# A change to a kernel

A Trainium2 kernel in raw Bass. Each change is traced through the code before it is run; then its result is given, and at the end why.

## The inputs

From the reference program:

~~~python
D_MODEL = 1024
BATCH = 1
SEQ = 512
DEPTH = 2
GRID_W = 64
CTX_LEN = 256
N_MIXERS = 2
RMS_EPS = 1e-6
RW_HEAD = 64
RW_WIDTH = D_MODEL
RW_HEADS = RW_WIDTH // RW_HEAD
W_LORA = 64
A_LORA = 64
RW_IN_COLS = 4 * RW_WIDTH + 2 * (W_LORA + A_LORA)
RW_MIX_COLS = 3 * RW_WIDTH + 2 * (W_LORA + A_LORA)
GN_EPS = 64e-5
DA_HEADS = 8
DA_HEAD = 64
DA_VHEAD = 2 * DA_HEAD
DA_QW = DA_HEADS * 2 * DA_HEAD
DA_VW = DA_HEADS * DA_VHEAD
DA_GW = DA_VW
DA_IN_COLS = 2 * DA_QW + DA_VW + DA_GW
SUBLN_EPS = 1e-5
ROPE_THETA = 10000.0
ROPE_FREQS = DA_HEAD // 4
Q_BLOCK = 128
N_A = (DEPTH + 1) // 2
N_B = DEPTH // 2
HEAD_DIM = 64
N_HEADS_MOBA = 6
N_HEADS_DIL = 6
N_HEADS_MEM = 4
D_MOBA = N_HEADS_MOBA * HEAD_DIM
D_DIL = N_HEADS_DIL * HEAD_DIM
D_MEM = N_HEADS_MEM * HEAD_DIM
D_MIX = D_MOBA + D_DIL + D_MEM
D_IN = 4 * D_MOBA + 4 * D_DIL + 2 * D_MEM
N_MEM = 256
MOBA_BLOCK = 256
MOBA_TOPK = 3
MOBA_Q_CHUNK = 32
DIL_PATTERNS = ((128, 1), (512, 4), (2048, 16))
EPS = 1e-6
def setup_inputs(seed=0):
    out = dict(first_inputs(seed))
    for name, value in second_inputs(seed + 1).items():
        if name != "x":
            out[name + "_2"] = value
    return out
def setup_inputs(seed=0):
    import zlib
    import numpy as np
    out = dict(_drawn_inputs(seed))
    spreads = {}
    factors = {'norm_g': 6.221,
     'rw_w2': 8.0,
     'rw_a0': 7.242,
     'rw_a2': 7.408,
     'rw_gn_g': 45.395,
     'rw_gn_b': 42.481,
     'da_qn': 8.0,
     'da_kn': 8.0,
     'da_lam': 8.0,
     'da_subln': 64.0,
     'mem_2': 2.775,
     'norm_g_2': 8.0,
     'mem_norm_g_2': 25.204,
     'qk_g_2': 8.0}
    for name, (base, spread) in spreads.items():
        noise = np.random.default_rng([zlib.crc32(name.encode()), seed]).standard_normal(out[name].shape)
        drawn = base * np.exp(spread * noise) if base else spread * noise
        out[name] = jnp.asarray(drawn.astype(out[name].dtype))
    for name, factor in factors.items():
        out[name] = (out[name] * factor).astype(out[name].dtype)
    return out
~~~

## The kernel

This version passes the check below. Parts that the changes do not touch are left out, as marked.

~~~python
from collections import Counter, namedtuple
from contextlib import ExitStack
import math
import numpy as np
import concourse.bass as bass
from concourse import mybir
ALU = mybir.AluOpType
ACT = mybir.ActivationFunctionType
F32 = mybir.dt.float32
F32R = mybir.dt.float32r
AX = mybir.AxisListType
NCTX, NLAT, NT = 256, 512, 768
# ... lines 13 to 24 left out
_n = 0
for _name, _w in (("ident", 128), ("ones", 128), ("blk", 128), ("eps", 8)):
# ... lines 27 to 33 stand in the diff
NBC = 2176
def constants():
    f = np.float32
    con = np.zeros((128, NCON), f)
    con[:, 0:128] = np.eye(128)
# ... lines 39 to 42 left out
    rc = np.zeros((128, NRC), f)
# ... lines 44 to 46 left out
    rc[:, 512:576] = np.tile(np.eye(64), (2, 1))
    masks = []
    for d in range(2):
# ... lines 50 to 53 left out
        lv = []
        for l in range(6):
            w = 1 << l
            b = (s // (2 * w)) == (q // (2 * w))
# ... lines 58 to 65 stand in the diff
                rc[:, o:o + 64] = np.tile(masks[d][z], (2, 1))
    ac = np.zeros((128, NAC), f)
# ... lines 68 to 73 left out
        ax, half, fr = c // 32, (c // 16) % 2, c % 16
# ... lines 75 to 83 left out
        half, fr = c // 32, c % 32
# ... lines 85 to 96 left out
NAMES = (
# ... lines 98 to 107 left out
    "scan_in0 scan_in1 s_zero s_set "
    "pp_mm pp_a pp_v pr_a pr_v pr_p iv_mm0 iv_a0 iv_v0 iv_mm1 iv_a1 iv_v1 ch_mm ch_s ch_o "
# ... lines 110 to 115 left out
def pace(*gens):
    left = [[0, n, g] for g, n in gens]
    while left:
        x = min(left, key=lambda x: (x[0] + 1) / x[1])
        x[0] += 1
        try:
            next(x[2])
        except StopIteration:
            left.remove(x)
def run(gen):
    for _ in gen:
        pass
def some(gen, n):
    for _ in range(n):
# ... lines 130 to 134 left out
class Place:
    def __init__(self, nc, ctx, T):
        self.nc, self.ctx, self.T = nc, ctx, T
        self.s = Signals(*[ctx.enter_context(nc.semaphore(n)) for n in NAMES])
        self.at = Counter()
        self.psum = ctx.enter_context(nc.psum_tensor("ps", [128, 8, 512], F32))
# ... lines 141 to 146 left out
        self.ident, self.ones, self.blk = self.C("ident"), self.C("ones"), self.C("blk")
        self.eps = {v: self.C("eps", k, 1) for k, v in enumerate((1e-6, 1e-5, 64e-5, 1e-12))}
        self.table = [""]
    def sb(self, c, name, cols, dtype=F32):
        return c.enter_context(self.nc.sbuf_tensor(name, [128] + list(cols), dtype))
# ... lines 152 to 165 left out
class Weights:
    def __init__(self, K, c, name, plan):
        self.K, self.plan = K, plan
# ... lines 169 to 175 left out
        for _, k in plan:
            self.first.append(p)
# ... lines 178 to 187 left out
    def split_hi(self, e, n):
        if n < len(self.plan):
# ... lines 190 to 192 left out
            e.activation(self.hi[:, n % 2], self.raw[:, n % 3], ACT.Copy).then_inc(self.K.s.w_hi, 1)
# ... lines 194 to 198 left out
def product_pe(K, e, W, n, x, cols, banks, free, ready=None):
# ... lines 200 to 202 left out
    for j, (a, b) in enumerate(cols):
        free(j)
        z = K.psum[:, banks[j], 0:b - a]
# ... lines 206 to 222 left out
class Rstd:
    def __init__(self, K, name, times, sums=True):
        self.K = K
# ... lines 226 to 235 left out
    def pe(self, e, i, m, lhs, sq):
        e.matmul(m, lhs, sq, start=True, stop=True).then_inc(self.ss, 1)
# ... lines 238 to 244 left out
    def dve_half(self, e, i, m, M, eps, n):
        e.wait_ge(self.ln, self.v0 + i + 1)
        e.tensor_scalar(M, m, 0.5 / n, 0.5 * eps, ALU.mult, ALU.add).then_inc(self.m, 1)
    def pool(self, e, i, M, r):
# ... lines 249 to 251 left out
        e.tensor_tensor(M, M, r, ALU.mult).then_inc(self.p, 1)
        e.wait_ge(self.p, 2 * v - 1)
        e.tensor_tensor(M, M, r, ALU.mult).then_inc(self.p, 1)
    def dve_last(self, e, i, M, r):
        e.wait_ge(self.p, 2 * (self.v0 + i + 1))
        e.scalar_tensor_tensor(out=r, in0=M, scalar=1.5, in1=r, op0=ALU.subtract, op1=ALU.mult,
# ... lines 258 to 266 left out
class Norm:
    def __init__(self, K, c, name, tag, x, W, streams, A, B, hT, n, own, banks, like=None):
        s = K.s
        self.K, self.x, self.W, self.streams, self.A, self.B, self.hT, self.n, self.own = (
            K, x, W, streams, A, B, hT, n, own)
# ... lines 272 to 283 left out
        self.cols, self.banks = spans(W), banks
# ... lines 285 to 289 left out
    def pe_sum(self, e, k):
        e.wait_ge(self.sq, self.sq0 + k + 1)
        for j, (a, b) in enumerate(self.cols):
            m = e.matmul(self.K.psum[:, self.banks[j], 0:b - a], self.K.ones, self.rows[k % self.n][:, a:b],
                         start=k == 0, stop=k == 7)
        m.then_inc(self.ss, 1)
    def sums(self, j):
        a, b = self.cols[j]
        return self.K.psum[:, self.banks[j], 0:b - a], self.R[:, a:b], self.rows[-1][:, a:b]
# ... lines 299 to 309 left out
    def act_tail(self, e):
        e.wait_ge(self.ss, self.ss0 + 8)
        for j in range(len(self.cols)):
            m, r, _ = self.sums(j)
# ... lines 314 to 318 left out
        for k in range(9):
            if k:
# ... lines 321 to 324 left out
                e.activation(self.hT[0][:, k - 1, 0:self.W], self.place(k - 1), ACT.Copy).then_inc(self.hi, 1)
# ... lines 326 to 331 left out
    def dve_tail(self, e):
        for j in range(len(self.cols)):
            m, r, M = self.sums(j)
            self.rs.dve_half(e, j, m, M, 1e-6, 1024.0)
        for j in range(len(self.cols)):
            m, r, M = self.sums(j)
            self.rs.dve_last(e, j, M, r)
        e.wait_ge(self.rs.r, self.rs.done(len(self.cols) - 1))
        for k in range(10):
            if k < 8:
# ... lines 342 to 344 left out
                for a, b, s in self.streams:
                    i = e.scalar_tensor_tensor(out=r[:, a:b], in0=self.x[:, k, a:b], scalar=self.A(k, s),
# ... lines 347 to 351 left out
    def pool_tail(self, e):
        for j in range(len(self.cols)):
            m, r, M = self.sums(j)
            self.rs.pool(e, j, M, r)
# ... lines 356 to 359 left out
class Modulation:
    def __init__(self, K, layer, ring, mrow):
        self.K, self.layer, self.ring, self.mrow = K, layer, ring, mrow
# ... lines 363 to 365 left out
        self.mm0, self.row0, self.tr0, self.out0 = (K.count("mod_" + w, k) for w, k in (
            ("mm", 24), ("row", 6), ("tr", 6), ("out", 8)))
# ... lines 368 to 373 left out
        K, c, kk = self.K, i // 4, i % 4
# ... lines 375 to 382 left out
    def act_row(self, e, c):
# ... lines 384 to 386 left out
        e.activation(self.mrow[0:2, c % 2, :], self.K.psum[0:2, c % 2, :], ACT.Copy).then_inc(self.K.s.mod_row, 1)
    def pe_turn(self, e, c):
        K = self.K
# ... lines 390 to 392 left out
        for m in range(4):
            i = e.matmul(K.psum[:, 2 + c % 2, 2 * m:2 * m + 2], self.mrow[0:2, c % 2, 128 * m:128 * m + 128],
                         K.ident[0:2, 0:2], start=True, stop=True)
        i.then_inc(K.s.mod_tr, 1)
    def dve_out(self, e, c):
        K = self.K
# ... lines 399 to 403 left out
    def dve_end(self, e):
        K, AB = self.K, self.K.AB[:, self.layer]
# ... lines 406 to 412 left out
class Mix:
    def __init__(self, K, c):
        self.K, T = K, K.T
# ... lines 416 to 423 left out
        A = lambda k, s: K.AB[:, 0, k, s:s + 1]
# ... lines 425 to 444 left out
        K = self.K
# ... lines 446 to 450 left out
    def act_mix(self, e, n, m, mucol, dst):
        K, s, i = self.K, self.K.s, m % 2
        pad = self.pads[i]
        self.W.split_hi(e, n + 1)
        def sink(j, a, b):
# ... lines 456 to 461 left out
            e.activation(pad[:, a + o:b + o], K.psum[:, (2 * n + j) % 4, 0:b - a], ACT.Copy).then_inc(s.evac_a, 1)
# ... lines 463 to 466 left out
        for (a, b), o in zip(self.cols, (0, 1)):
            e.activation(dst[:, a:b], pad[:, a + o + 1:b + o + 1], ACT.Copy,
                         scale=self.omu[:, 0, mucol:mucol + 1]).then_inc(s.mix_own, 1)
    def dve_mix(self, e, n, m, mucol, dst):
        K, s, i = self.K, self.K.s, m % 2
# ... lines 472 to 494 left out
        K, s = self.K, self.K.s
# ... lines 496 to 515 left out
        K, s = self.K, self.K.s
# ... lines 517 to 540 left out
        K, s, S7 = self.K, self.K.s, self.s7[gp % 2]
# ... lines 542 to 563 left out
        K, s, u = self.K, self.K.s, gp % 2
# ... lines 565 to 602 left out
        K, s, u = self.K, self.K.s, gp % 2
# ... lines 604 to 619 left out
        K, s = self.K, self.K.s
# ... lines 621 to 630 left out
        K, s = self.K, self.K.s
# ... lines 632 to 641 left out
        K, s = self.K, self.K.s
# ... lines 643 to 648 left out
        K, s = self.K, self.K.s
# ... lines 650 to 654 left out
    def together(self, project, post, decays):
        run(project(0))
        dg = decays()
        for gp in range(8):
            if gp < 7:
                fill = [(some(dg, 6), 6)] if gp == 1 else []
                pace((post(gp), 7), (project(gp + 1), 12), *fill)
            else:
                pace((post(gp), 7), (dg, 6))
    def sp(self, e):
        K = self.K
# ... lines 666 to 675 left out
        K, s = self.K, self.K.s
# ... lines 677 to 691 left out
        K, s = self.K, self.K.s
# ... lines 693 to 711 left out
        K, s = self.K, self.K.s
# ... lines 713 to 743 left out
TILES = [(r, c) for r in range(2) for c in range(2)]
QUADS = [(a, b) for a in range(2) for b in range(2)]
def half(x):
    return slice(64 * x, 64 * x + 64)
def blk64(i):
    return slice(64 * i, 64 * i + 64)
class Scan:
    def __init__(self, K, c):
        self.K = K
        s = K.s
        self.rc = K.sb(c, "rc", [NRC])
# ... lines 755 to 758 left out
        self.inv = K.sb(c, "pinv", [2, 2, 128])
        self.be, self.ka = (K.sb(c, n, [2, 2, 2, 64]) for n in ("be", "ka"))
# ... lines 761 to 770 stand in the diff
        self.QG, self.H = K.sb(c, "QG", [2, 2, 2, 256]), K.sb(c, "H", [2, 2, 256])
        self.S = K.sb(c, "S", [2, 4, 64])
# ... lines 773 to 776 left out
        self.rs = Rstd(K, "ra", 16, False)
# ... lines 778 to 785 stand in the diff
        for u in range(-1, 26):
            if u < 24:
                self.pp_use[u] = len(self.use)
                for z, sem in enumerate((s.pp_a, s.pp_a, s.pp_v, s.pp_v, s.pp_v, s.pp_a, s.pp_a)):
                    if z == 5 and u < 23:
                        self.cum_use[u + 1] = len(self.use)
                    if (u >= 0 or z == 5) and (u < 23 or z != 5):
                        n[sem] += 1
                        self.use.append((sem, n[sem]))
            for gp in self.read_with(u):
                self.ro_use[gp] = len(self.use)
                n[s.pp_v] += 1
                self.use.append((s.pp_v, n[s.pp_v]))
                self.use.append((s.ra_m, self.rs.done(2 * gp + 1)))
# ... lines 800 to 818 left out
        K, s, w, g = self.K, self.K.s, u % 2, u // 6
# ... lines 820 to 843 left out
    def pe_cum(self, e, u):
        K, s = self.K, self.K.s
        self.fetched(e, u)
        self.free(e, self.cum_use[u])
        for d, p in QUADS:
# ... lines 849 to 851 left out
    def pe_prepare(self, e, u):
        K, s, ps, w = self.K, self.K.s, self.K.psum, u % 3
        i = self.pp_use[u]
        A, R = self.arrays(u)
# ... lines 856 to 858 left out
        for z, src in ((0, self.ka), (1, self.be)):
            for d, c in QUADS:
                m = e.transpose(ps[:, z, 128 * (2 * d + c):128 * (2 * d + c) + 128], src[:, d, c], K.ident)
# ... lines 862 to 864 left out
        for d, c in QUADS:
            e.transpose(ps[:, 0, 128 * (2 * d + c):128 * (2 * d + c) + 128], v[:, d, c], K.ident)
        e.wait_ge(s.pr_v, 2 * u + 2)
        for d, p in QUADS:
            m = e.transpose(ps[:, 1, 128 * (2 * d + p):128 * (2 * d + p) + 128], A[:, p, d, :], K.ident)
# ... lines 870 to 882 stand in the diff
        for d, c in QUADS:
            for j, p in TILES:
                out = ps[half(p), j, :].rearrange("x (a b) -> x a b", a=2)[:, :, blk64(2 * d + c)]
                m = e.matmul(out, self.ka[half(j), d, c, p, :], self.ARI[half(j), u % 4, p, 0:2, blk64(2 * d + c)], start=True,
# ... lines 887 to 890 left out
        for d, c in QUADS:
            for j, p in TILES:
                m = e.matmul(ps[half(p), j, blk64(2 * d + c)], self.be[half(j), d, c, p, :],
                             R[half(j), p, d, blk64(c)], start=True, stop=True)
# ... lines 895 to 900 left out
        for d, j in QUADS:
            for p, c in TILES:
                m = e.matmul(ps[half(c), p, blk64(2 * d + j)], self.LK[half(p), w, j, blk64(2 * d + c)],
# ... lines 904 to 908 left out
    def act_cum(self, e, u):
        K, s, ps, w, i = self.K, self.K.s, self.K.psum, u % 3, self.cum_use[u]
# ... lines 911 to 917 stand in the diff
        e.wait_ge(s.pp_mm, i + 1)
# ... lines 919 to 921 left out
        e.activation(order(A), cum[:, :, :, 1, :], ACT.Exp).then_inc(s.pp_a, 1)
    def dve_cum(self, e, u):
        s, w = self.K.s, u % 3
        A, R = self.arrays(u)
# ... lines 926 to 928 left out
        e.tensor_tensor(order(A), order(A), self.stream(u, 3), ALU.mult).then_inc(s.pr_v, 1)
        e.wait_ge(s.pr_p, 3 * u + 1)
        e.tensor_tensor(order(R), order(R), self.stream(u, 2), ALU.mult).then_inc(s.pr_v, 1)
    def pool_cum(self, e, u):
# ... lines 933 to 945 left out
        for i, dst in ((0, self.be), (1, self.ka)):
# ... lines 947 to 950 left out
    def act_prepare(self, e, u):
        s, ps, w, i = self.K.s, self.K.psum, u % 3, self.pp_use[u]
# ... lines 953 to 959 stand in the diff
        e.wait_ge(s.pp_mm, i + 2)
        e.activation(flat(self.vax[:, w, 0:2]), both, ACT.Copy).then_inc(s.pp_a, 1)
# ... lines 962 to 969 left out
        e.activation(self.vax[:, w, 2].rearrange("x (d p) j t -> x p d (j t)", d=2),
                     ps[:, 0:2, 0:256].rearrange("x p (d n) -> x p d n", d=2), ACT.Copy).then_inc(s.pp_a, 1)
        yield
    def dve_prepare(self, e, u):
        s, ps, w, i = self.K.s, self.K.psum, u % 3, self.pp_use[u]
        twice = lambda m: m.unsqueeze(1).to_broadcast([128, 2, m.shape[-1]])
        yield
        yield
# ... lines 978 to 986 stand in the diff
        yield
        e.wait_ge(s.pp_mm, i + 5)
        e.copy_predicated(self.bkl[:, w, 0].rearrange("x q j t -> x j q t"),
                          self.mB.rearrange("x (q t) -> x q t", t=64).unsqueeze(1).to_broadcast([128, 2, 4, 64]),
                          ps[:, 0:2, 0:256].rearrange("x j (q t) -> x j q t", t=64)).then_inc(s.pp_v, 1)
# ... lines 992 to 1000 left out
            yield
# ... lines 1002 to 1072 stand in the diff
                m = e.matmul(ps[half(p), x + c, 128 * (2 * d + j):128 * (2 * d + j) + 128],
                             self.E6[half(c), j, blk64(2 * d + p)],
                             self.vax[half(c), w, 1:3, 2 * d + p, j, :],
# ... lines 1076 to 1082 stand in the diff
                m = e.matmul(out, self.W[half(p), c, 128 * (2 * d + j):128 * (2 * d + j) + 64],
# ... lines 1084 to 1090 stand in the diff
                e.matmul(ps[half(j), x + p, q], self.bkl[half(p), w, 1, 2 * d + c, j, :], self.vax[half(p), w, 0, 2 * d + c, j, :], start=True,
                         stop=False)
            for p, j in TILES:
                W2 = self.W[half(p), c, 128 * (2 * d + j) + 64:128 * (2 * d + j) + 128]
                e.matmul(ps[half(j), x + p, q], self.bkl[half(p), w, 2, 2 * d + c, j, :], W2, start=False, stop=True)
            for p, j in TILES:
                e.matmul(ps[half(j), x + p, blk64(4 + 2 * d + c)], self.vax[half(p), w, 0, 2 * d + c, j, :],
                         self.LK[half(p), w, j, blk64(4 + 2 * d + c)], start=True, stop=False)
            for p, j in TILES:
                W2 = self.W[half(p), c, 128 * (2 * d + j) + 64:128 * (2 * d + j) + 128]
                m = e.matmul(ps[half(j), x + p, blk64(4 + 2 * d + c)], W2, self.bkl[half(p), w, 0, 2 * d + c, j, :], start=False,
                             stop=True)
        m.then_inc(mm, 1)
        yield
    def act_invert(self, e, u):
        s, ps = self.K.s, self.K.psum
# ... lines 1107 to 1129 stand in the diff
        for d in range(2):
            if self.first(u, d):
# ... lines 1132 to 1134 left out
                m = e.activation(self.group(u)[:, :, 128 * n:128 * n + 128], banks[:, :, 256 + 128 * d:384 + 128 * d],
                                 ACT.Copy)
        m.then_inc(a, 1)
        yield
    def dve_invert(self, e, u):
        s, ps, w = self.K.s, self.K.psum, u % 3
# ... lines 1141 to 1170 stand in the diff
            o = self.group(u)[:, :, 128 * n:128 * n + 128]
            m = e.tensor_tensor(o, o, banks[:, :, 256 + 128 * d:384 + 128 * d], ALU.add)
        if later:
            m.then_inc(v, 1)
        else:
# ... lines 1176 to 1190 stand in the diff
            if z:
                e.wait_ge(s.ch_s, z)
# ... lines 1193 to 1199 left out
            for p, d in QUADS:
                c = h if d == 0 else 1 - h
                for j in range(2):
                    e.matmul(ps[half(j), 6 + j, blk64(2 * p + d)], G[half(j), p, blk64(2 * d + c)],
                             S[half(j), sc, 2 * p + d, :], start=False, stop=(p, d) == (1, 1))
            low = 0 if self.tile(u, 0) < self.tile(u, 1) else 1
            for p, d in QUADS:
                c = h if d == 0 else 1 - h
                for j in range(2):
                    m = e.matmul(ps[half(j), 6 + j, blk64(4 + 2 * (d ^ low) + p)], S[half(j), sc, 2 * p + d, :],
                                 Q[half(j), p, blk64(2 * d + c)], start=True, stop=True)
            m.then_inc(s.ch_mm, 1)
            yield
    def dve_chain(self, e, u):
        s, ps, S = self.K.s, self.K.psum, self.S
        o = self.group(u).rearrange("x p (q t) -> x q p t", t=64)
        for h in range(2):
# ... lines 1217 to 1219 left out
            for j in range(2):
                pc = self.pcs[half(j), u % 5].rearrange("x p d c -> x p (d c)")[:, :, self.at_step(h)]
                m = e.tensor_tensor(S[half(j), 1 - sc].rearrange("x (p d) v -> x p d v", p=2),
                                    ps[half(j), 6 + j, 0:256].rearrange("x (p d v) -> x p d v", p=2, d=2),
                                    pc.unsqueeze(3).to_broadcast([64, 2, 2, 64]), ALU.mult)
# ... lines 1225 to 1232 stand in the diff
                                    ALU.add)
            m.then_inc(s.ch_o, 1)
# ... lines 1235 to 1239 left out
    def none_chain(self, e, u):
        for _ in range(2):
# ... lines 1242 to 1245 left out
        K, s = self.K, self.K.s
# ... lines 1247 to 1263 left out
        K, s = self.K, self.K.s
# ... lines 1265 to 1281 left out
    def dve_readout(self, e, gp):
        K, s = self.K, self.K.s
# ... lines 1284 to 1291 left out
        m.then_inc(s.pp_v, 1)
# ... lines 1293 to 1305 left out
        K, s = self.K, self.K.s
# ... lines 1307 to 1325 left out
    def together(self, cum, prepare, invert, chain, readout):
        def prepared(u):
            if u < 24:
                yield from prepare(u)
            for gp in self.read_with(u):
                yield from readout(gp)
        inverts = {}
        def inverse(u, n):
            if u not in inverts:
                inverts[u] = invert(u)
# ... lines 1336 to 1349 stand in the diff
        run(prepared(24))
        run(prepared(25))
    def sp(self, e):
        K = self.K
# ... lines 1354 to 1374 left out
    def pool(self, e):
        s = self.K.s
# ... lines 1377 to 1388 stand in the diff
        self.together(lambda u: self.pool_cum(e, u), lambda u: self.pool_prepare(e, u), lambda u: self.none_invert(e, u),
                      lambda u: self.none_chain(e, u), lambda gp: self.pool_readout(e, gp))
        e.wait_ge(s.y_out0, 128)
class Mid:
    def __init__(self, K, c, W, hT, ring, mrow):
        self.K, self.W = K, W
# ... lines 1395 to 1398 left out
        A = lambda k, s: K.AB[:, 1, k, s:s + 1]
        B = lambda k, s: K.modc[:, 1, k, s:s + 1]
        self.norm = Norm(K, c, "nx", "1", self.x, NT, [(0, 256, 1), (256, 768, 0)], A, B, hT, 2, True, (4, 5))
# ... lines 1402 to 1404 left out
        K = self.K
# ... lines 1406 to 1412 left out
        K, s = self.K, self.K.s
# ... lines 1414 to 1425 left out
    def act(self, e):
        K, s = self.K, self.K.s
        y_in = (s.y_in0, s.y_in1, s.y_in2, s.y_in3)
        self.W.split_hi(e, 0)
        for k in range(8):
            e.wait_ge(y_in[k % 4], 16 * (k // 4 + 1))
            e.activation(self.yT[0][:, k, :], self.yr[k % 4][:, :], ACT.Copy).then_inc(s.y_hi, 1)
# ... lines 1433 to 1442 left out
        K, s = self.K, self.K.s
# ... lines 1444 to 1461 left out
        K, s = self.K, self.K.s
# ... lines 1463 to 1477 left out
class Diff:
    def __init__(self, K, c, W, hT, x2):
        self.K, self.W, self.hT, self.x2 = K, W, hT, x2
# ... lines 1481 to 1497 left out
        self.use = []
        s = K.s
        for h in range(8):
            E = lambda i: (s.evac_a, self.ea0 + 6 * h + i)
            M = lambda i: (s.ra_m, self.ra.done(3 * h + i))
            N = lambda i: (s.nr_sin, 2 * h + i)
            t = lambda i: (s.tok_c, 2 * h + i)
            self.use += [E(1), E(2), M(0), E(3), N(1), E(4), M(1), M(2), E(5), N(2), E(6), t(1), t(2)]
# ... lines 1506 to 1514 left out
    def pe_project(self, e, h):
        K, s, psum = self.K, self.K.s, self.K.psum
# ... lines 1517 to 1548 left out
        for j, (a, c) in enumerate(((0, 4), (4, 6))):
            bank = self.take(e, i + 11 + j)
            for z in range(a, c):
                m = e.transpose(psum[:, bank, 128 * (z - a):128 * (z - a) + 128], self.vt[:, 128 * z:128 * z + 128],
                                K.ident)
# ... lines 1554 to 1556 left out
    def act_project(self, e, h):
        K, s, psum = self.K, self.K.s, self.K.psum
        n, i, b = 8 + 4 * h, 13 * h, h % 2
        ev = self.ea0 + 6 * h
        def evac(out, bank, block, j):
            e.wait_ge(s.prod, self.W.prod(block, j))
            e.activation(out, psum[:, bank, 0:out.shape[-1]], ACT.Copy).then_inc(s.evac_a, 1)
# ... lines 1564 to 1597 left out
        K.table[0] = "silu"
# ... lines 1599 to 1601 left out
        K, s, psum = self.K, self.K.s, self.K.psum
# ... lines 1603 to 1666 left out
    def pe_attend(self, e, h):
        K, s, psum, b = self.K, self.K.s, self.K.psum, h % 2
# ... lines 1669 to 1679 left out
        def turn(qt, n0, n1):
# ... lines 1681 to 1689 left out
            for n in range(n0, n1):
                m = e.transpose(psum[:, 3, 128 * (n - n0):128 * (n - n0) + 128],
                                self.p[0][z % 3][:, 128 * n:128 * n + 128], K.ident)
# ... lines 1693 to 1716 left out
    def act_attend(self, e, h):
        K, s, psum, b = self.K, self.K.s, self.K.psum, h % 2
# ... lines 1719 to 1733 left out
        for qt in range(4):
# ... lines 1735 to 1740 left out
            e.activation(self.aT[b][:, 0:4, 128 * qt:128 * qt + 128],
                         psum[:, 3, :].rearrange("p (n c) -> p n c", c=128), ACT.Copy).then_inc(s.tr_a, 1)
            yield
        e.wait_ge(s.pv_mm, h + 1)
        e.activation(self.x2[:, h, :], psum[:, 3, :], ACT.Copy).then_inc(s.pv_c, 1)
# ... lines 1746 to 1752 left out
        K, s, psum, b = self.K, self.K.s, self.K.psum, h % 2
# ... lines 1754 to 1803 left out
        for _ in range(11):
# ... lines 1805 to 1809 left out
    def act_split(self, e, h):
# ... lines 1811 to 1813 left out
        e.activation(self.hT[0][:, h, 0:512], self.x2[:, h, :], ACT.Copy).then_inc(s.yt_hi, 1)
# ... lines 1815 to 1824 left out
        for _ in attend(7):
# ... lines 1826 to 1830 left out
        K, s = self.K, self.K.s
# ... lines 1832 to 1838 left out
        K, s = self.K, self.K.s
# ... lines 1840 to 1849 left out
        K, s = self.K, self.K.s
# ... lines 1851 to 1857 left out
    def dve(self, e):
        K, s = self.K, self.K.s
        sm, lv = K.sm, K.Q("lam")
# ... lines 1861 to 1886 left out
class Second:
    def __init__(self, K, c, W, x2):
        self.K, self.W, self.x2 = K, W, x2
        two = lambda name, cols: [K.sb(c, f"{name}{i}", cols) for i in range(2)]
        half = lambda name, w: (K.sb(c, name + "h", [8, w], F32R), K.sb(c, name + "l", [8, w], F32R))
# ... lines 1892 to 1899 left out
        with ExitStack() as cl:
            self.mem = K.sb(cl, "mem", [8, 256])
            for l in range(2):
                A = lambda k, s, l=l: K.Q("ng2", 8 * l + k, 1)
# ... lines 1904 to 1910 left out
        self.turns = [barrier(K) for _ in range(3)]
# ... lines 1912 to 1918 left out
        self.use, self.use0 = [], []
        s = K.s
        for P in range(16):
            self.use0.append(len(self.use))
            E = lambda i: (s.evac_a, self.ea0 + 4 * P + i)
            M = lambda i: (s.ra_m, self.ra.done(2 * P + i))
# ... lines 1925 to 1947 left out
        K, s, psum, o = self.K, self.K.s, self.K.psum, self.c0
# ... lines 1949 to 1978 left out
        bank = self.take(e, i + 6 + 2 * t)
# ... lines 1980 to 1984 left out
    def act_project(self, e, P):
        K, s, psum, o = self.K, self.K.s, self.K.psum, self.c0
        n, i, b, w, t = self.block(P), self.use0[P], P % 2, self.wide(P), self.kind(P) < 2
        def evac(out, use, z):
            e.wait_ge(s.prod, self.W.prod(n + z, 0))
            e.activation(out, psum[:, use % 3, 0:out.shape[-1]], ACT.Copy).then_inc(s.evac_a, 1)
# ... lines 1991 to 2019 left out
        K.table[0] = "silu"
# ... lines 2021 to 2023 left out
        K, s, psum, o = self.K, self.K.s, self.K.psum, self.c0
# ... lines 2025 to 2105 left out
        K, s, psum, o, b = self.K, self.K.s, self.K.psum, self.c0, P % 2
# ... lines 2107 to 2141 left out
    def act_attend(self, e, P):
        K, s, psum, o = self.K, self.K.s, self.K.psum, self.c0
# ... lines 2144 to 2152 left out
        def finish(z):
            i, (j, qt), n = 8 * P + z, divmod(z, 4), self.keys(P, z)
            if i % 2:
# ... lines 2156 to 2158 left out
                e.activation(self.aT[(2 * P + j) % 3][:, 0:n // 128, 128 * qt:128 * qt + 128],
                             psum[:, 7, 0:n].rearrange("p (n c) -> p n c", c=128), ACT.Copy).then_inc(s.tr_a, 1)
# ... lines 2161 to 2164 left out
        e.activation(self.yT[0][:, P % 8, :], self.yo[:, :], ACT.Copy).then_inc(s.yt_hi, 1)
    def dve_attend(self, e, P):
        K, s, psum, o = self.K, self.K.s, self.K.psum, self.c0
# ... lines 2168 to 2206 left out
        for _ in range(10):
# ... lines 2208 to 2217 left out
        K, s = self.K, self.K.s
# ... lines 2219 to 2230 left out
        K, s, o = self.K, self.K.s, self.c0
# ... lines 2232 to 2254 left out
        K, s = self.K, self.K.s
# ... lines 2256 to 2272 left out
        K, s = self.K, self.K.s
# ... lines 2274 to 2297 left out
def build(nc, T):
    with ExitStack() as ctx:
        K = Place(nc, ctx, T)
# ... lines 2301 to 2335 left out
        def _(e):
# ... lines 2337 to 2348 left out
        def _(e):
# ... lines 2350 to 2359 left out
        def _(e):
# ... lines 2361 to 2370 left out
        def _(e):
# ... lines 2372 to 2381 left out
        def _(e):
# ... lines 2383 to 2391 left out
def kernel(**inputs):
# ... lines 2393 to 2396 left out
    I = {k: _np.asarray(v) for k, v in inputs.items()}
# ... lines 2398 to 2447 left out
    T, feed = {}, {}
# ... lines 2449 to 2451 left out
        T[k] = nc.dram_tensor("in_" + k, a.shape, _mybir.dt.float32, kind="ExternalInput").ap()
    for k, shape in (("str", (8, 6, 128, 7, 128)), ("bg", (8, 128, 2, 768)), ("sg", (2, 6, 128, 1024)),
                     ("y", (128, 8, 768))):
        T[k] = nc.dram_tensor("s_" + k + "_dram", shape, _mybir.dt.float32, kind="Internal").ap()
# ... lines 2456 to 2461 left out
~~~

## The check

Each version is built for the chip and then run in the instruction-level simulator with its race detector on. The run must end, and the outputs must be finite and agree with the reference within bounds. A version can fail by a data race, a semaphore race, a deadlock, NaN or inf, wrong values, a read of memory that it has not written, or a refusal by the build. The simulator fills memory that was never written with NaN and refuses most reads of bytes that still belong to an earlier tile. The race detector takes semaphore waits and drains, with what follows from them, as order. Queue order serves between TensorE's matmuls and transposes, except in the row-tile case below; on another engine it does not order a compute instruction's write after an earlier compute instruction's read, whatever the distance. It also counts as data races, when nothing orders them, two engines on one PSUM bank and 32-partition quadrant, reads included; two matmuls from different row tiles of one tiling mode into one bank and quadrant; and two Pool instructions in which different Q7 cores both read or both write the same 16 partitions, the cores being counted from each operand's start partition. A wait on an engine's compute instruction covers its earlier compute instructions. Most reads of SBUF or PSUM bytes last written under another tensor's name are refused, padding included.

## Change 1, to the kernel above

~~~diff
--- before.py
+++ after.py
@@ -27,7 +27,7 @@
     CCOLS[_name] = (_n, _w)
     _n += _w
 NCON = _n
-NRC = 576 + 2560
+NRC = 576 + 2048
 ACOLS = {"rot1": (0, 128), "rot2": (128, 128), "cos1": (256, 768), "sin1": (1024, 768)}
 NAC = 1792
 BCOLS = {"rot2": (0, 128), "cos2": (128, 512), "sin2": (640, 512), "mw1": (1152, 512), "mw2": (1664, 512)}
@@ -58,8 +58,8 @@
             so, qo = (s // w) % 2, (q // w) % 2
             lv.append(b & ((so == 0) & (qo == 1) if d == 0 else (so == 1) & (qo == 0)))
         before, upto = (s < q, s <= q) if d == 0 else (s > q, s >= q)
-        masks.append([before, lv[0].T, before, upto, lv[0]] + [lv[l].T for l in range(1, 6)])
-    for z in range(10):
+        masks.append([before, upto, lv[0]] + [lv[l].T for l in range(1, 6)])
+    for z in range(8):
         for d in range(2):
             for x in range(2):
                 o = 576 + 256 * z + 128 * d + 64 * x
@@ -761,10 +761,10 @@
         self.pcs = K.sb(c, "pcs", [5, 2, 2, 2])
         self.bkl = K.sb(c, "bkl", [3, 3, 4, 2, 64])
         self.vax = K.sb(c, "vax", [3, 3, 4, 2, 64])
-        self.LD = K.sb(c, "LD", [3, 2, 512])
+        self.L = K.sb(c, "L", [3, 2, 256])
         self.LK = K.sb(c, "LK", [3, 2, 512])
-        self.EY = K.sb(c, "EY", [2, 512])
-        self.Y = K.sb(c, "Y", [4, 2, 256])
+        self.E1, self.D1 = K.sb(c, "E1", [4, 2, 64]), K.sb(c, "D1", [4, 2, 64])
+        self.Y = K.sb(c, "Y", [5, 2, 256])
         self.DE = K.sb(c, "DE", [2, 2, 2, 512])
         self.E6 = K.sb(c, "E6", [2, 256])
         self.W = K.sb(c, "W", [2, 512])
@@ -778,8 +778,8 @@
         self.cols = spans(NT)
         self.I64 = self.rc[:, 512:576]
         mask = lambda a, n: self.rc[:, 576 + a:576 + a + n].bitcast(mybir.dt.int32)
-        self.mL, self.mK, self.mB, self.mE = mask(0, 512), mask(512, 512), mask(768, 256), mask(1024, 512)
-        self.mY = [mask(1536 + 256 * i, 256) for i in range(4)]
+        self.mL, self.mK, self.mB, self.mE = mask(0, 256), mask(0, 512), mask(256, 256), mask(512, 256)
+        self.mY = [mask(768 + 256 * i, 256) for i in range(5)]
         self.use, self.pp_use, self.ro_use = [], {}, {}
         n = Counter()
         self.cum_use = {}
@@ -870,13 +870,10 @@
         m.then_inc(s.pp_mm, 1)
         yield
         self.free(e, i + 2)
-        be = lambda j, p, d, c: self.be[half(j), d, c, p, :]
-        a = lambda j, p, d, c: A[half(j), p, d, blk64(c)]
         for d, p in QUADS:
-            for z, lhs, rhs in ((0, be, a), (4, a, be)):
-                for j, c in TILES:
-                    m = e.matmul(ps[half(c), j, blk64(z + 2 * d + p)], lhs(j, p, d, c), rhs(j, p, d, c), start=True,
-                                 stop=True)
+            for j, c in TILES:
+                m = e.matmul(ps[half(c), j, blk64(2 * d + p)], self.be[half(j), d, c, p, :],
+                             A[half(j), p, d, blk64(c)], start=True, stop=True)
         m.then_inc(s.pp_mm, 1)
         yield
         self.free(e, i + 3)
@@ -911,7 +908,7 @@
         A, R = self.arrays(u)
         order = lambda x: x.rearrange("x p d t -> x d p t")
         if u >= 4:
-            e.wait_ge(*self.iv_at(u - 4, v=6))
+            e.wait_ge(*self.iv_at(u - 4, v=7))
         if u:
             e.wait_ge(s.pr_p, 3 * u)
         cum = ps[:, 0:2, :].rearrange("x d (p s t) -> x d p s t", p=2, s=2)
@@ -953,7 +950,7 @@
         flat = lambda x: x.rearrange("x k q j t -> x (k q j t)")
         both = ps[:, 0:2, :].rearrange("x k n -> x (k n)")
         if u >= 3:
-            e.wait_ge(*self.iv_at(u - 3, mm=13))
+            e.wait_ge(*self.iv_at(u - 3, mm=15))
         e.wait_ge(s.pp_mm, i + 1)
         e.activation(flat(self.bkl[:, w, 1:3]), both, ACT.Copy).then_inc(s.pp_a, 1)
         yield
@@ -978,9 +975,9 @@
         if u == 0:
             e.wait_ge(s.s_zero, 13)
         if u >= 3:
-            e.wait_ge(*self.iv_at(u - 3, mm=13))
+            e.wait_ge(*self.iv_at(u - 3, mm=15))
         e.wait_ge(s.pp_mm, i + 3)
-        e.copy_predicated(self.LD[:, w], twice(self.mL), ps[:, 0:2, :]).then_inc(s.pp_v, 1)
+        e.copy_predicated(self.L[:, w], twice(self.mL), ps[:, 0:2, 0:256]).then_inc(s.pp_v, 1)
         yield
         e.wait_ge(s.pp_mm, i + 4)
         e.copy_predicated(self.LK[:, w], twice(self.mK), ps[:, 0:2, :]).then_inc(s.pp_v, 1)
@@ -1002,71 +999,72 @@
     def iv_at(self, u, a=None, v=None, mm=None):
         M, A, V = self.iv[u % 2]
         if a is not None:
-            return A, 7 * (u // 2) + a
+            return A, 12 * (u // 2) + a
         if v is not None:
-            return V, self.v_before(u) + v
-        return M, 13 * (u // 2) + mm
-    def v_before(self, u):
-        return 7 * (u // 2)
+            return V, 8 * (u // 2) + v
+        return M, 15 * (u // 2) + mm
     def pe_level(self, e, u, l, b):
         K, ps = self.K, self.K.psum
         w, x = u % 3, 2 + 2 * (u % 2)
         D = self.DE[:, u % 2, l % 2]
-        o = 256 if l == 1 else 0
+        if l > 1:
+            for d, h in QUADS:
+                e.transpose(ps[:, x + h, 256 + 128 * d:384 + 128 * d], D[:, h, 128 * d:128 * d + 128], K.ident)
         for d, q in QUADS:
             for c, h in TILES:
                 j, p = (h, q) if b == "j" else (q, h)
                 if l == 1:
-                    rhs = self.LD[half(c), w, j, blk64(4 + 2 * d + p)]
+                    rhs = self.D1[half(c), 2 * d + p, j, :]
                 elif b == "p":
                     rhs = D[half(c), j, blk64(2 * d + p)]
                 else:
                     rhs = D[half(c), p, blk64(2 * d + j)]
-                m = e.matmul(ps[half(h), x + c, o + 64 * (2 * d + q):o + 64 * (2 * d + q) + 64],
-                             self.LD[half(c), w, j, blk64(2 * d + p)], rhs, start=True, stop=True)
+                m = e.matmul(ps[half(h), x + c, blk64(2 * d + q)], self.L[half(c), w, j, blk64(2 * d + p)], rhs,
+                             start=True, stop=True)
         m.then_inc(self.iv[u % 2][0], 1)
-    def pe_update(self, e, u, l, b):
-        K, ps = self.K, self.K.psum
+    def pe_update(self, e, u, l):
+        ps = self.K.psum
         x = 2 + 2 * (u % 2)
         old = self.DE[:, u % 2, l % 2]
         for d, q in QUADS:
             for h, c in TILES:
-                Y = (self.EY[half(h), c, blk64(4 + 2 * d + q)] if l == 1 else
-                     self.Y[half(h), l - 2, c, blk64(2 * d + q)])
-                E = self.EY[half(h), c, blk64(2 * d + q)] if l == 1 else old[half(h), q, blk64(4 + 2 * d + c)]
-                if l < 5:
-                    e.matmul(ps[half(c), x + h, blk64(2 * d + q)], E, Y, start=True, stop=True)
-                else:
-                    m = e.matmul(ps[half(c), x + h, blk64(2 * d + q)], Y, E, start=True, stop=True)
-            if l < 5:
-                for h, c in TILES:
-                    Y = (self.EY[half(h), q, blk64(4 + 2 * d + c)] if l == 1 else
-                         self.Y[half(h), l - 2, q, blk64(2 * d + c)])
-                    E = self.EY[half(h), q, blk64(2 * d + c)] if l == 1 else old[half(h), c, blk64(4 + 2 * d + q)]
-                    m = e.matmul(ps[half(c), x + h, blk64(4 + 2 * d + q)], Y, E, start=True, stop=True)
+                Y = self.Y[half(h), l - 1, c, blk64(2 * d + q)]
+                E = self.E1[half(h), 2 * d + q, c, :] if l == 1 else old[half(h), q, blk64(4 + 2 * d + c)]
+                z = (E, Y) if l < 5 else (Y, E)
+                m = e.matmul(ps[half(c), x + h, blk64(2 * d + q)], *z, start=True, stop=True)
         m.then_inc(self.iv[u % 2][0], 1)
     def pe_invert(self, e, u):
         K, s, ps, w, I = self.K, self.K.s, self.K.psum, u % 3, self.I64
         x, mm = 2 + 2 * (u % 2), self.iv[u % 2][0]
         e.wait_ge(*self.use[self.pp_use[u] + 2])
         if u >= 2:
-            e.wait_ge(*self.iv_at(u - 2, a=7))
-            e.wait_ge(*self.iv_at(u - 2, v=7))
+            e.wait_ge(*self.iv_at(u - 2, a=12))
+            e.wait_ge(*self.iv_at(u - 2, v=8))
         for c, j in TILES:
-            e.matmul(ps[half(j), x + c, 0:256], I[half(c), :], self.LD[half(c), w, j, 0:256], start=True, stop=True)
+            m = e.matmul(ps[half(j), x + c, 0:256], I[half(c), :], self.L[half(c), w, j, :], start=True, stop=True)
+        m.then_inc(mm, 1)
+        yield
+        e.wait_ge(*self.iv_at(u, v=1))
+        for z in range(4):
+            m = e.transpose(ps[:, x, 128 * z:128 * z + 128], self.E1[:, z], K.ident)
+        m.then_inc(mm, 1)
+        yield
+        e.wait_ge(*self.iv_at(u, a=1))
         self.pe_level(e, u, 1, "j")
         yield
         for l in range(1, 5):
-            e.wait_ge(*self.iv_at(u, v=l))
-            self.pe_update(e, u, l, "jp"[1 - l % 2])
-            yield
-            e.wait_ge(*self.iv_at(u, a=l))
+            e.wait_ge(*self.iv_at(u, v=l + 1))
+            e.wait_ge(*self.iv_at(u, a=2 * l - 1))
+            self.pe_update(e, u, l)
+            yield
+            e.wait_ge(*self.iv_at(u, a=2 * l))
             self.pe_level(e, u, l + 1, "jp"[l % 2])
             yield
-        e.wait_ge(*self.iv_at(u, v=5))
-        self.pe_update(e, u, 5, "j")
-        yield
-        e.wait_ge(*self.iv_at(u, a=5))
+        e.wait_ge(*self.iv_at(u, v=6))
+        e.wait_ge(*self.iv_at(u, a=9))
+        self.pe_update(e, u, 5)
+        yield
+        e.wait_ge(*self.iv_at(u, a=10))
         e.wait_ge(*self.use[self.x_use(u)])
         for d, j in QUADS:
             for c, p in TILES:
@@ -1076,7 +1074,7 @@
                              start=True, stop=True)
         m.then_inc(mm, 1)
         yield
-        e.wait_ge(*self.iv_at(u, a=6))
+        e.wait_ge(*self.iv_at(u, a=11))
         for d, c in QUADS:
             for p, j in TILES:
                 out = ps[half(j), x + p, :].rearrange("x (a b) -> x a b", a=2)[:, :, blk64(2 * d + c)]
@@ -1084,7 +1082,7 @@
                              self.bkl[half(p), w, 0:3:2, 2 * d + c, j, :], start=True, stop=True)
         m.then_inc(mm, 1)
         yield
-        e.wait_ge(*self.iv_at(u, v=6))
+        e.wait_ge(*self.iv_at(u, v=7))
         for d, c in QUADS:
             q = blk64(2 * d + c)
             for p, j in TILES:
@@ -1107,23 +1105,31 @@
         x, (mm, a, v) = 2 + 2 * (u % 2), self.iv[u % 2]
         banks = ps[:, x:x + 2, :]
         yield
+        e.wait_ge(*self.iv_at(u, mm=2))
+        if u:
+            e.wait_ge(*self.iv_at(u - 1, mm=3))
+        e.activation(self.D1.rearrange("x q j t -> x (q j t)"), ps[:, x, :], ACT.Copy).then_inc(a, 1)
+        yield
+        yield
         for l in range(1, 5):
-            e.wait_ge(*self.iv_at(u, mm=2 * l))
-            e.activation(self.DE[:, u % 2, 1 - l % 2], banks, ACT.Copy).then_inc(a, 1)
-            yield
-            yield
-        e.wait_ge(*self.iv_at(u, mm=10))
-        if u:
-            e.wait_ge(*self.iv_at(u - 1, mm=11))
-        e.activation(self.E6[:, :, :], banks[:, :, 0:256], ACT.Copy).then_inc(a, 1)
-        yield
-        e.wait_ge(*self.iv_at(u, mm=11))
+            e.wait_ge(*self.iv_at(u, mm=2 * l + 2))
+            e.activation(self.DE[:, u % 2, 1 - l % 2, :, 0:256], banks[:, :, 0:256], ACT.Copy).then_inc(a, 1)
+            yield
+            e.wait_ge(*self.iv_at(u, mm=2 * l + 3))
+            e.activation(self.DE[:, u % 2, 1 - l % 2, :, 256:512], banks[:, :, 256:512], ACT.Copy).then_inc(a, 1)
+            yield
+        e.wait_ge(*self.iv_at(u, mm=12))
         if u:
             e.wait_ge(*self.iv_at(u - 1, mm=13))
+        e.activation(self.E6[:, :, :], banks[:, :, 0:256], ACT.Copy).then_inc(a, 1)
+        yield
+        e.wait_ge(*self.iv_at(u, mm=13))
+        if u:
+            e.wait_ge(*self.iv_at(u - 1, mm=15))
         e.activation(self.W[:, :, :], banks, ACT.Copy).then_inc(a, 1)
         yield
         yield
-        e.wait_ge(*self.iv_at(u, mm=13))
+        e.wait_ge(*self.iv_at(u, mm=15))
         if u >= 2:
             e.wait_ge(s.ch_mm, 2 * (u - 1))
         m = e.activation(self.H[:, u % 2], banks[:, :, 0:256], ACT.Copy)
@@ -1141,30 +1147,32 @@
         x, (mm, a, v) = 2 + 2 * (u % 2), self.iv[u % 2]
         banks = ps[:, x:x + 2, :]
         twice = lambda m: m.unsqueeze(1).to_broadcast([128, 2, m.shape[-1]])
+        blocks = lambda m: m.rearrange("x (q t) -> x q t", t=64).unsqueeze(1).to_broadcast([128, 2, 4, 64])
         e.wait_ge(*self.iv_at(u, mm=1))
         if u:
-            e.wait_ge(*self.iv_at(u - 1, mm=2))
-        e.copy_predicated(self.EY[:, :, :], twice(self.mE), banks).then_inc(v, 1)
-        yield
-        for l in range(2, 6):
-            yield
-            e.wait_ge(*self.iv_at(u, mm=2 * l - 1))
+            e.wait_ge(*self.iv_at(u - 1, mm=4))
+        e.copy_predicated(self.E1.rearrange("x q c t -> x c q t"), blocks(self.mE),
+                          banks[:, :, 0:256].rearrange("x c (q t) -> x c q t", t=64)).then_inc(v, 1)
+        yield
+        for l in range(1, 6):
+            yield
+            e.wait_ge(*self.iv_at(u, mm=2 * l + 1))
             if u:
-                e.wait_ge(*self.iv_at(u - 1, mm=2 * l))
-            e.copy_predicated(self.Y[:, l - 2], twice(self.mY[l - 2]), banks[:, :, 0:256]).then_inc(v, 1)
-            yield
-        yield
-        yield
-        e.wait_ge(*self.iv_at(u, mm=12))
+                e.wait_ge(*self.iv_at(u - 1, mm=2 * l + 2))
+            e.copy_predicated(self.Y[:, l - 1], twice(self.mY[l - 1]), banks[:, :, 0:256]).then_inc(v, 1)
+            yield
+        yield
+        yield
+        e.wait_ge(*self.iv_at(u, mm=14))
         if u >= 2:
             e.wait_ge(s.ch_mm, 2 * (u - 1))
         e.tensor_tensor(self.QG[:, u % 2].rearrange("x p k n -> x p (k n)"), banks,
                         self.ARI[:, u % 4, :, 1:3].rearrange("x p k n -> x p (k n)"), ALU.add).then_inc(v, 1)
         yield
-        e.wait_ge(*self.iv_at(u, a=7))
+        e.wait_ge(*self.iv_at(u, a=12))
         if u:
             e.wait_ge(s.ch_o, 2 * self.chained)
-            e.wait_ge(*self.iv_at(u - 1, v=7))
+            e.wait_ge(*self.iv_at(u - 1, v=8))
         later = [d for d in range(2) if not self.first(u, d)]
         for d in later:
             n = self.tile(u, d)
@@ -1176,15 +1184,15 @@
             e.nop().then_inc(v, 1)
         yield
     def none_invert(self, e, u):
-        for _ in range(13):
+        for _ in range(15):
             yield
     def at_step(self, h):
         return slice(1, 3) if h else slice(0, 4, 3)
     def pe_chain(self, e, u):
         s, ps = self.K.s, self.K.psum
         S, Q, G, H = self.S, self.QG[:, u % 2, :, 0], self.QG[:, u % 2, :, 1], self.H[:, u % 2]
-        e.wait_ge(*self.iv_at(u, a=7))
-        e.wait_ge(*self.iv_at(u, v=6))
+        e.wait_ge(*self.iv_at(u, a=12))
+        e.wait_ge(*self.iv_at(u, v=7))
         for h in range(2):
             z = 2 * u + h
             sc = z % 2
@@ -1225,8 +1233,8 @@
             m.then_inc(s.ch_s, 1)
             at = sorted((2 * self.tile(u, d) + (h if d == 0 else 1 - h)) for d in range(2))
             if h == 0:
-                e.wait_ge(*self.iv_at(u, v=7))
-                e.wait_ge(*self.iv_at(u, a=7))
+                e.wait_ge(*self.iv_at(u, v=8))
+                e.wait_ge(*self.iv_at(u, a=12))
             for j in range(2):
                 oj = o[half(j), at[0]:at[1] + 1:at[1] - at[0]]
                 m = e.tensor_tensor(oj, oj, ps[half(j), 6 + j, 256:512].rearrange("x (d p t) -> x d p t", d=2, p=2),
@@ -1336,14 +1344,14 @@
             return some(inverts[u], n), n
         cum(0)
         run(prepared(0))
-        pace(inverse(0, 7), (prepared(1), 7))
-        pace(inverse(0, 6), inverse(1, 7), (prepared(2), 7))
+        pace(inverse(0, 8), (prepared(1), 7))
+        pace(inverse(0, 7), inverse(1, 8), (prepared(2), 7))
         for u in range(24):
             parts = [(chain(u), 3)]
             if u + 1 < 24:
-                parts.append(inverse(u + 1, 6))
+                parts.append(inverse(u + 1, 7))
             if u + 2 < 24:
-                parts.append(inverse(u + 2, 7))
+                parts.append(inverse(u + 2, 8))
             if u + 3 < 24:
                 parts.append((prepared(u + 3), 11 if self.read_with(u + 3) else 7))
             pace(*parts)
@@ -1377,12 +1385,12 @@
         e.wait_ge(s.tables, 48)
         eye = lambda n: self.I64.unsqueeze(1).to_broadcast([128, n, 64])
         for t in range(3):
-            e.tensor_copy(self.LD[:, t].rearrange("x j (n t) -> x (j n) t", t=64), eye(16)).then_inc(s.s_zero, 1)
+            e.tensor_copy(self.L[:, t].rearrange("x j (n t) -> x (j n) t", t=64), eye(8)).then_inc(s.s_zero, 1)
         for t in range(4):
             e.tensor_copy(self.ARI[:, t, :, 2].rearrange("x p (n t) -> x p n t", t=64),
                           self.I64.unsqueeze(1).unsqueeze(1).to_broadcast([128, 2, 4, 64])).then_inc(s.s_zero, 1)
-        e.tensor_copy(self.EY.rearrange("x j (n t) -> x (j n) t", t=64), eye(16)).then_inc(s.s_zero, 1)
-        e.tensor_copy(self.Y.rearrange("x l j (n t) -> x (l j n) t", t=64), eye(32)).then_inc(s.s_zero, 1)
+        e.tensor_copy(self.E1.rearrange("x q c t -> x (q c) t"), eye(8)).then_inc(s.s_zero, 1)
+        e.tensor_copy(self.Y.rearrange("x l j (n t) -> x (l j n) t", t=64), eye(40)).then_inc(s.s_zero, 1)
         e.memset(self.LK[:, :, :, :], 0.0).then_inc(s.s_zero, 1)
         for t in range(3):
             e.memset(self.bkl[:, t, 0], 0.0).then_inc(s.s_zero, 1)
~~~

### Trace

1. Hunks in order.
- `NRC` drops to 576 + 2048, and the mask list goes from 10 to 8 entries.
- `LD` [3,2,512] becomes `L` [3,2,256]; `EY` becomes `E1` and `D1`; `Y` gets 5 levels.
- Mask views `mL, mK, mB, mE, mY` are re-based.
- `pe_prepare` keeps only the be/a product, columns 0:256 of banks 0 and 1.
- Waits in `act_cum`, `act_prepare` and `dve_prepare` are renumbered.
- `iv_at` strides become a 12, v 8, mm 15.
- `pe_level` gains transposes into columns 256:512 of banks x and x+1; `pe_update` loses its upper half; `pe_invert` gains a transpose step.
- `act_invert` gets `D1` and splits the `DE` copy in two; `dve_invert` writes `E1` and five `Y`.
- `none_invert`, `pe_chain`, `dve_chain`, the pace counts and the Pool fills are renumbered.

2. Masks. The new order is before, upto, lv0, lv1.T to lv5.T at offsets 0, 256, 512, 768 and on. `mL` = before, `mK` = before and upto, `mB` = 256 = upto, `mE` = 512 = lv0, `mY[i]` = 768 + 256i, ending at 2048. These are the masks that the old offsets selected, and 8 × 256 fills the new `NRC` exactly.

3. Counts on the three semaphores of one tile.
- PE: identity product 1, `E1` transposes 2, level 1 gives 3. In the loop, update l gives 2l+2 and level l+1 gives 2l+3, so 4 to 11. Update 5 gives 12, then 13, 14 and 15.
- ACT: `D1` 1, pairs 2l and 2l+1 up to 9, `E6` 10, `W` 11, `H` 12.
- DVE: `E1` 1, `Y` 2 to 6, `QG` 7, last 8.

The strides 15, 12 and 8 match. Yields are 15 on PE (3+8+1+3), 15 on ACT (1+2+8+1+2+1) and 15 on DVE (1+10+2+1+1), the same as `range(15)` and the 8+7 split.

4. Do the new transposes yield the blocks that the removed matmuls made? `E1[half j, 2d+p, c]` transposed lands at `D1[half c, 2d+p, j]`, which is the block `pe_level` reads with `self.D1[half(c), 2 * d + p, j, :]`. For l > 1, low block `D[half c, h, 2d+q]` lands on partitions half(q), bank x+h, columns 256 + 128d + 64c. The old upper update wrote Y^T E, the transpose of the low E^T Y, at that same place. The values agree. The 3-D operand `self.E1[:, z]` has the form of `src[:, d, c]`, already used in a transpose, and its output is 128 fp32 columns per partition.

5. Does each PE step wait for the readers of the banks that it overwrites?
- The `E1` transposes wait v=1, so DVE has left banks x and x+1.
- Level 1 waits a=1, so ACT has left bank x.
- Update l waits v=l+1 and a=2l-1; level l+1 waits a=2l.
- For l=1: update 1 waits v=2, a=1; level 2 waits a=2. For l=4: update 4 waits v=5, a=7; level 5 waits a=8. Update 5 waits v=6, a=9.

PE against each reader is closed by these waits.

6. Do the two readers meet each other in those banks? Take u=0, x=2, where no `if u:` wait applies. After level 2 mm is 5.
- ACT, l=1: `e.wait_ge(*self.iv_at(u, mm=2 * l + 3))` is mm=5, then it reads `banks[:, :, 256:512]`, which is banks 2 and 3 on all 128 partitions.
- DVE, l=2: `e.wait_ge(*self.iv_at(u, mm=2 * l + 1))` is mm=5, then `copy_predicated(self.Y[:, 1], ..., banks[:, :, 0:256])`, again banks 2 and 3 on all 128 partitions.

Both start from the same increment.

7. Is there any other edge between those two reads? ACT's preceding wait is mm=4 and its next is mm=6; DVE's preceding wait is mm=3 and its next is mm=7. Neither engine waits on the other's `a` or `v` between. PE joins them only afterwards, in update 2, with v=3 and a=3. So ACT's read may precede, follow or overlap DVE's, with no happens-before either way. The columns are disjoint, but the Trainium skill's PSUM page says that any two of TensorE, ScalarE and VectorE in one bank and 32-partition quadrant collide, ScalarE read with VectorE read included, even at disjoint columns. The check counts that as a data race.

8. Is it one trip only? For the middle trip, ACT l=2 waits mm=7 and DVE l=3 waits mm=7. For the last, ACT l=4 waits mm=11 and DVE l=5 waits mm=11. So four pairs occur per tile, in every one of 24 tiles. At u > 0 DVE adds `iv_at(u - 1, mm=2 * l + 2)`, a PE count of the earlier tile, which does not involve ACT's read. In the former code ACT waited mm=2l and DVE mm=2l-1, with PE waiting for each between, so the readers alternated. The split of the `DE` copy is what puts both on one count.

9. Buffers across tiles.
- `D1` is rewritten after `iv_at(u - 1, mm=3)`, the level that reads it.
- `E1` is rewritten after mm=4 of u-1, past both the transposes (2) and update 1 (4).
- `Y[l-1]` is rewritten after mm=2l+2, its update.
- `E6` waits 13 and `W` waits 15 of u-1.
- `L` is rewritten after mm=15 of u-3.

Each closes on its last reader or past it.

10. Fills and space. The Pool fills increment `s_zero` 3+4+1+1+1+3 = 13 times, matching `e.wait_ge(s.s_zero, 13)`. `E1` and all five `Y` slices are filled by name before their predicated writes. `D1` is written whole by ACT before level 1. `L` shrinks by 6 KiB per partition and `rc` by 2 KiB; `E1` and `D1` together equal `EY`, and `Y` gains 2 KiB, so space falls.

11. Hang. Each PE wait names a count that ACT or DVE reaches from an earlier mm: a=3 needs mm 5, v=3 needs mm 5, and update 2 then gives 6. No cycle is seen.

12. Weighing. Values, counts, fills and space hold. The ACT read of columns 256:512 and the DVE read of columns 0:256 of the same two banks, both released by mm=2l+3, are unordered on every schedule, first in tile 0 at mm=5. The forecast is a PSUM bank conflict reported as a data race.

Verdict before the run: it fails with a data race (chance of passing: 4 in 100).

### Result

The version failed with a data race.

~~~text
PsumBankConflict: PSUM bank conflict (core 0): Activation READ(ps) and the earlier DVE READ(ps) both use PSUM bank 2, partitions 0-31, and nothing orders them: the earlier instruction is DVE instruction #277 and engine Activation is only synchronized with DVE instructions through #275.
Prior Instruction I-6953 : DVE CopyPredicated wait:S[iv_mm0]>=5 out=[dt.float32@Y_set+512:[[2560, 128], [1, 512]]] in=[dt.int32@rc_set+1600:[[2624, 128], [0, 2], [1, 256]], dt.float32@ps_set+1024:[[4096, 128], [512, 2], [1, 256]]]  update:S[iv_v0]++1
Current Instruction I-3016 : ACT Activation wait:S[iv_mm0]>=5 out=[dt.float32@DE_set+256:[[4096, 128], [512, 2], [1, 256]]] in=[dt.float32@ps_set+1280:[[4096, 128], [512, 2], [1, 256]], 0, 1, 0] func=ActivationFunctionType.Copy  update:S[iv_a0]++1
~~~

## Trying a fix

Steps 6 to 8 found it. In bank 2, partitions 0-31, the DVE `CopyPredicated` into `Y_set+512` and the Activation copy into `DE_set+256` both wait only `S[iv_mm0]>=5`. Waiting for `v=l + 2` puts each of ACT's four upper reads behind its DVE partner.

~~~diff
--- before.py
+++ after.py
@@ -1117,4 +1117,5 @@
             yield
             e.wait_ge(*self.iv_at(u, mm=2 * l + 3))
+            e.wait_ge(*self.iv_at(u, v=l + 2))
             e.activation(self.DE[:, u % 2, 1 - l % 2, :, 256:512], banks[:, :, 256:512], ACT.Copy).then_inc(a, 1)
             yield
~~~

The DVE copies released by mm 5, 7, 9 and 11 give v 3, 4, 5 and 6, exactly `l + 2` for l from 1 to 4. DVE needs no ACT result of that same step, and both engines pace the steps alike, so no cycle is seen. Counts, values and space stay as they were. The remaining risk is a later fault that this early conflict hid, or one that rests on left-out lines. Chance of passing: 88 in 100.

The patched version passed the check.

The pass confirms that the added wait orders the reads at mm 5, 7, 9 and 11 and that no second fault was hidden, in the simulator only, since the patched version was not run on a chip. The patch cures the fault. It gives up only the overlap of ACT's upper copy with the DVE copy of the same level; the split copy and the transposes stay. A wait on ACT's count before the DVE copy would be another place to order the pair.

## Why change 1 failed

The deciding rule is the check's own: two engines on one PSUM bank and 32-partition quadrant conflict, reads included, unless something orders them. Before the change, ACT's single `DE` copy and the DVE copies hung on alternate PE counts, with a PE wait between them.

A chip would be harmed if the reads overlapped: the Trainium skill's PSUM page reports `PSUM_COLLISION` and wrong data for a ScalarE read against a VectorE read, disjoint columns included. How often they would overlap here was not run.

The trace in hindsight. The forecast was right, and by the true cause. Steps 6 and 7 decided it, and they hold. Step 8's four pairs per tile recount as mm 5, 7, 9 and 11, matching the patch's v of 3 to 6 for l = 1 to 4.

The passing of the patched version settles, in the simulator, the points that steps 2, 4, 9, 10 and 11 closed on masks, values, buffer reuse, fills and hangs, since the patch adds only one wait.

To carry over. Whenever two engines access one PSUM bank and 32-partition quadrant, look for waits that order one access after the other, directly or through a third engine. This holds for two reads and for disjoint columns too, and a shared wait on the same matmul count does not order the two readers.
